# A change to a kernel

A Trainium2 kernel in Tile. Each change is traced through the code before it is run; then its result is given, and at the end why.

## The inputs

From the reference program:

~~~python
D_MODEL = 2048
BATCH = 1
SEQ = 256
DEPTH = 2
N_A = DEPTH // 2
N_B = DEPTH - N_A
POOL_WINDOWS = (2, 4, 8, 16)
N_POOL_GROUPS = len(POOL_WINDOWS)
POOL_GROUP = D_MODEL // N_POOL_GROUPS
N_DIFF_HEADS = D_MODEL // 256
DIFF_HEAD_DIM = D_MODEL // N_DIFF_HEADS // 2
V_HEAD_DIM = 2 * DIFF_HEAD_DIM
ROT_DIM = DIFF_HEAD_DIM // 4
ROPE_THETA = 500000.0
Q_BLOCK = 128
D_FF = -(-8 * D_MODEL // (3 * 256)) * 256
EPS = 1e-6
kernel_name = "yoco_pool_diffattn_hybrid"
_drawn_inputs = setup_inputs
def setup_inputs(seed: int = 0) -> dict:
    key = jax.random.key(seed)
    ks = jax.random.split(key, 20)
    f32 = jnp.float32
    D = D_MODEL
    def gain(k, shape):
        return 1.0 + 0.05 * jax.random.normal(k, shape, f32)
    return {
        "x": jax.random.normal(ks[0], (BATCH, SEQ, D), f32),
        "norm_mix_pre": gain(ks[1], (DEPTH, D)),
        "norm_mix_post": gain(ks[2], (DEPTH, D)),
        "norm_ffn_pre": gain(ks[3], (DEPTH, D)),
        "norm_ffn_post": gain(ks[4], (DEPTH, D)),
        "w_pool": jax.random.normal(ks[5], (N_A, N_POOL_GROUPS, POOL_GROUP, POOL_GROUP), f32) * POOL_GROUP ** -0.5,
        "pool_scale": 1.0 + 0.1 * jax.random.normal(ks[6], (N_A, D), f32),
        "kv_norm": gain(ks[7], (D,)),
        "w_kv": jax.random.normal(ks[8], (D, 2 * D), f32) * D ** -0.5,
        "w_q": jax.random.normal(ks[9], (N_B, D, D), f32) * D ** -0.5,
        "lambda_q1": 0.1 * jax.random.normal(ks[10], (N_B, DIFF_HEAD_DIM), f32),
        "lambda_k1": 0.1 * jax.random.normal(ks[11], (N_B, DIFF_HEAD_DIM), f32),
        "lambda_q2": 0.1 * jax.random.normal(ks[12], (N_B, DIFF_HEAD_DIM), f32),
        "lambda_k2": 0.1 * jax.random.normal(ks[13], (N_B, DIFF_HEAD_DIM), f32),
        "subln_gain": gain(ks[14], (N_B, V_HEAD_DIM)),
        "w_o": jax.random.normal(ks[15], (N_B, D, D), f32) * D ** -0.5,
        "w_ffn_gate": jax.random.normal(ks[16], (DEPTH, D, D_FF), f32) * D ** -0.5,
        "w_ffn_up": jax.random.normal(ks[17], (DEPTH, D, D_FF), f32) * D ** -0.5,
        "w_ffn_down": jax.random.normal(ks[18], (DEPTH, D_FF, D), f32) * D_FF ** -0.5,
    }
def setup_inputs(seed=0):
    import zlib
    import numpy as np
    out = dict(_drawn_inputs(seed))
    spreads = {}
    factors = {}
    for name, (base, spread) in spreads.items():
        noise = np.random.default_rng([zlib.crc32(name.encode()), seed]).standard_normal(out[name].shape)
        drawn = base * np.exp(spread * noise) if base else spread * noise
        out[name] = __import__('jax').numpy.asarray(drawn.astype(out[name].dtype))
    for name, factor in factors.items():
        out[name] = (out[name] * factor).astype(out[name].dtype)
    return out
~~~

## The kernel

This version passes the check below. Parts that the changes do not touch are left out, as marked.

~~~python
import math
from contextlib import ExitStack
import numpy as np
import concourse.bass as bass
import concourse.tile as tile
from concourse import mybir
from concourse.masks import make_identity
from concourse._compat import with_exitstack
F32 = mybir.dt.float32
F32R = mybir.dt.float32r
I32 = mybir.dt.int32
AF = mybir.ActivationFunctionType
ALU = mybir.AluOpType
AX = mybir.AxisListType
PSUM = bass.MemoryType.PSUM
P = 128
D = 2048
S = 256
NT = D // P
DFF = 5632
FT = DFF // P
NH = 8
HD = 128
VD = 256
ROT = 32
CB = 512
KC = 2
AHEAD = 3
RAWS = 11
LEAD = 8
QT = 4
SETS = 4
SLOTS = 68
def seven(i):
    return True
HASTE = 200
WINDOWS = (2, 4, 8, 16)
EPS = 1e-6
SPAN = 144
LAMBDA_INIT = 0.8 - 0.6 * math.exp(-0.3 * 1)
SCALE = HD ** -0.5
MASKED = -1e30
LAM = 5 * NT + 2
NCOL = LAM + 4
RSQRT_SEED = float(0x5F3759DF)
@with_exitstack
def yoco_kernel(ctx: ExitStack, tc: tile.TileContext, ins, out):
    nc = tc.nc
    const = ctx.enter_context(tc.tile_pool(name="const", bufs=1))
    hlp = ctx.enter_context(tc.tile_pool(name="hlp", bufs=SLOTS))
    wp = ctx.enter_context(tc.tile_pool(name="wp", bufs=3))
    tmp = ctx.enter_context(tc.tile_pool(name="tmp", bufs=2))
    tiny = ctx.enter_context(tc.tile_pool(name="tiny", bufs=2))
    dram = ctx.enter_context(tc.tile_pool(name="dram", bufs=1, space=bass.MemoryType.DRAM))
    psm = ctx.enter_context(tc.tile_pool(name="psm", bufs=6, space=PSUM))
    pss = ctx.enter_context(tc.tile_pool(name="pss", bufs=2, space=PSUM))
    count = [0]
    def uid(s):
        count[0] += 1
        return f"{s}_{count[0]}"
    def slot(dtype=F32):
        return hlp.tile([P, 512], dtype, tag="hl", name=uid("hl"))
    def bank():
        return psm.tile([P, 512], F32, tag="mm", name=uid("mm"))
    def side():
        return pss.tile([P, 512], F32, tag="ms", name=uid("ms"))
    def half(tag="h", bufs=4):
        return tmp.tile([P, 256], F32, tag=tag, name=uid(tag), bufs=bufs)
    def small(n, tag, dtype=F32, bufs=2):
        return tiny.tile([P, n], dtype, tag=tag, name=uid(tag), bufs=bufs)
    xrow = [[slot() for _ in range(4)] for _ in range(2)]
    x_in = ins["x"][0]
    for c in range(4):
        for tb in range(2):
            nc.sync.dma_start(xrow[tb][c], x_in[tb * P:(tb + 1) * P, c * CB:(c + 1) * CB])
    band = []
    for i in range(2):
        band.append(slot()[:, :2 * (SPAN + 16)].rearrange("p (g u) -> p g u", g=2))
        nc.sync.dma_start(band[i], ins["band"][:, 2 * i:2 * i + 2, :])
    cols = const.tile([P, NCOL], F32, name="cols")
    nc.gpsimd.dma_start(cols, ins["cols"])
    ident = const.tile([P, P], F32, name="ident")
    make_identity(nc, ident)
    ones = const.tile([P, P], F32, name="ones")
    nc.gpsimd.memset(ones, 1.0)
    eps = const.tile([P, 1], F32, name="eps")
    nc.vector.memset(eps, EPS)
    mask = const.tile([P, 2 * P], F32, name="mask")
# ... lines 89 to 95 left out
    def piece(w, r, c0):
        pieces.append(w[r:r + KC * P, c0:c0 + CB].rearrange("(kt p) n -> p kt n", p=P))
        return len(pieces) - 1
    def plan_block(w, rows, c0):
        for r in range(0, rows, KC * P):
            plan.append(("split", piece(w, r, c0)))
    def plan_plain(w0, c0, w1, c1):
        for r in range(0, D, KC * P):
            for w, c in ((w0, c0), (w1, c1)):
                plan.append(("split", piece(w, r, c)))
    def plan_seven(w, c0, c1):
# ... lines 107 to 109 left out
        def at(r0, c):
            return [piece(w, r0 + i * KC * P, c) for i in range(n)]
# ... lines 112 to 118 left out
        t1 = [("t1", key, i) for i in range(n)]
        early = [("sum", t1[i], b11[i], b12[i], True, False) for i in range(n)]
        early += [("sum", b12[i], b12[i], b22[i], False, False) for i in range(n)]
        place = len(plan)
        for i, e in enumerate(early):
            plan.insert(place - (len(early) - i) - 1, e) if place > 2 * len(early) else plan.append(e)
        t2 = [("sum", b11[i], t1[i], b22[i], False, False) for i in range(n)]
        t4 = [("sum", b21[i], b11[i], b21[i], False, True) for i in range(n)]
        body = []
        body += [("split", b11[i]) for i in range(n)]
# ... lines 129 to 142 left out
    LEFT = (FT - 4 * SETS) // KC
    ORDER = []
# ... lines 145 to 174 left out
    PAIRS = (DFF // CB - 1) // 2
    def plan_ffn(l):
        w_g, w_u = ins["w_ffn_gate"][l], ins["w_ffn_up"][l]
        plan_plain(w_g, 2 * PAIRS * CB, w_u, 2 * PAIRS * CB)
        for i in range(PAIRS):
            for n, w in enumerate((w_g, w_u)):
                if seven(2 * i + n):
                    plan_seven(w, 2 * i * CB, (2 * i + 1) * CB)
                else:
                    plan_plain(w, 2 * i * CB, w, (2 * i + 1) * CB)
        plan_down(ins["w_ffn_down"][l])
# ... lines 186 to 205 left out
    ready = []
# ... lines 207 to 209 left out
    def load_weights(upto):
        while loaded[0] < min(upto, len(by_turn)):
            i = by_turn[loaded[0]]
            raw = wp.tile([P, KC, CB], F32, tag="wr", name=uid("wr"), bufs=RAWS)
            nc.sync.dma_start(raw, pieces[i])
            raws[i] = raw
            loaded[0] += 1
    gate = [None, None]
    def behind(i, ins):
        if gate[i] is not None:
            tc.add_manual_dep(
                ins.ins, gate[i].ins.name,
                mybir.DependencyInfo(mybir.DependencyClass.NoSync, mybir.DependencyReason.DATA), reason="queue")
    def taken(i):
        uses[i] -= 1
        got = raws[i]
        if not uses[i]:
            del raws[i]
        return got
    def stage_weights(upto):
        while len(ready) < upto and staged[0] < len(plan):
            op = plan[staged[0]]
            staged[0] += 1
            for i in (op[1:2] if op[0] == "split" else op[2:4]):
                if isinstance(i, int):
                    load_weights(turns_of[i] + 1)
            if op[0] == "sum":
                _, to, a, b, new, by_dma = op
                if new:
                    raws[to] = wp.tile([P, KC, CB], F32, tag="wr", name=uid("wr"), bufs=RAWS)
                dst, x0, x1 = taken(to), taken(a), taken(b)
                if by_dma:
                    nc.gpsimd.dma_start(dst, x0 if b == to else x1, accum_op=ALU.add)
                else:
                    behind(1, nc.vector.tensor_tensor(out=dst, in0=x0, in1=x1, op=ALU.add))
            else:
                src = taken(op[1])
                wh = wp.tile([P, KC, CB], F32R, tag="wh", name=uid("wh"), bufs=AHEAD + 1)
                wl = wp.tile([P, KC, CB], F32R, tag="wl", name=uid("wl"), bufs=AHEAD + 1)
                behind(0, nc.scalar.copy(wh, src))
                behind(1, nc.vector.tensor_tensor(out=wl, in0=src, in1=wh.bitcast(F32), op=ALU.subtract))
                ready.append((wh, wl))
            load_weights(loaded_for(staged[0]))
    seen = [0]
    met = [0]
    def loaded_for(step):
        while met[0] < step:
            op = plan[met[0]]
            met[0] += 1
            for i in (op[1:2] if op[0] == "split" else op[2:4]):
                if isinstance(i, int):
                    seen[0] = max(seen[0], turns_of[i] + 1)
        return seen[0] + LEAD
    used = [0]
    def take_weights():
        i = used[0]
        used[0] += 1
        got = ready[i]
        ready[i] = None
        return got
    def next_weights():
        stage_weights(used[0] + 1 + AHEAD)
        return take_weights()
    later = []
    def nothing():
        pass
    def run_later(n=1):
        for _ in range(min(n, len(later))):
            later.pop(0)()
    def parts(xs, k, tb):
        if isinstance(xs[k], tuple):
            c = (k % 2) * S + tb * P
            return xs[k][0][:, c:c + P], xs[k][1][:, c:c + P]
        return xs[k][:, tb * P:(tb + 1) * P], xs[k][:, S + tb * P:S + (tb + 1) * P]
    def triple(ps, x, w, j, first, last):
        nc.tensor.matmul(ps, x[0], w[0][:, j, :], start=first, stop=False, skip_group_check=True)
        nc.tensor.matmul(ps, x[0], w[1][:, j, :], start=False, stop=False, skip_group_check=True)
        nc.tensor.matmul(ps, x[1], w[0][:, j, :], start=False, stop=last, skip_group_check=True)
    def group_plain(xs, feed=None, pace=lambda k0: 1, ahead=None):
        ps = [[bank() for _ in range(2)] for _ in range(2)]
        def product(tb, c, k0, w):
            for j in range(KC):
                k = k0 + j
                triple(ps[tb][c], parts(xs, k, tb), w, j, k == 0, k == NT - 1)
# ... lines 294 to 310 left out
        for k0 in range(k1, NT, KC):
            if feed is not None:
                feed(k0)
            for c in range(2):
                w = next_weights()
                for tb in range(2):
                    product(tb, c, k0, w)
                run_later(pace(k0))
        return [[lambda tb=tb, c=c: ps[tb][c] for c in range(2)] for tb in range(2)]
    def group_seven(xs, mix, pace=1):
        x, y = bank(), bank()
        z = v = None
        def product(ps, side_of, first, n=QT):
            for k0 in range(0, n, KC):
                w = next_weights()
                for j in range(KC):
                    triple(ps, side_of(k0 + j), w, j, first and k0 + j == 0, False)
                run_later(pace)
        def keep(ps):
            s = slot()
            with tc.high_priority(offset=HASTE):
                nc.scalar.copy(s, ps)
            return s
        def of(name):
            hi, lo = mix[name]
            return lambda k: (hi[:, k * P:(k + 1) * P], lo[:, k * P:(k + 1) * P])
        product(x, lambda k: parts(xs, k, 0), True)
        u1 = keep(x)
        product(y, lambda k: parts(xs, QT + k, 0), True)
        product(x, of("s2"), False)
        u2 = keep(x)
        z = bank()
        product(z, of("s1"), True)
        d = slot()
        with tc.high_priority(offset=HASTE):
            nc.vector.tensor_tensor(out=d, in0=z, in1=u2, op=ALU.subtract)
        product(x, of("s3"), False)
        u3 = keep(x)
        v = bank()
        product(v, of("s4"), True)
        product(x, lambda k: parts(xs, QT + k, 1), False)
        ps = [[y, v], [x, z]]
        for k0 in range(2 * QT, NT, KC):
            for c in range(2):
                w = next_weights()
                for tb in range(2):
                    for j in range(KC):
                        k = k0 + j
                        triple(ps[tb][c], parts(xs, k, tb), w, j, False, k == NT - 1)
                run_later(pace)
        def sum_of(ps, other, op):
            def get():
                s = slot()
                with tc.high_priority(offset=HASTE):
                    nc.vector.tensor_tensor(out=s, in0=ps, in1=other, op=op)
                return s
            return get
        return [
            [sum_of(y, u1, ALU.add), sum_of(v, d, ALU.add)],
            [lambda: x, sum_of(z, u3, ALU.subtract)],
        ]
    def block_r(xs, done, feed=None, tail=0, ps=None, k_from=0, pace=1):
        fresh = ps is None
        if fresh:
            ps = [bank() for _ in range(2)]
        end = len(xs) - 1
        def product(tb, k0, w):
            for j in range(KC):
                k = k0 + j
                triple(ps[tb], parts(xs, k, tb), w, j, fresh and k == 0, k == end)
        tail *= KC
        for k0 in range(k_from, len(xs) - tail, KC):
            if feed is not None:
                feed(k0)
            w = next_weights()
            for tb in range(2):
                product(tb, k0, w)
            run_later(pace)
        if tail:
            k1 = len(xs) - tail
            ws = []
            stage_weights(used[0] + AHEAD + 1)
            for k0 in range(k1, len(xs), KC):
                if feed is not None:
                    feed(k0)
                ws.append(take_weights())
                product(0, k0, ws[-1])
            done(0, ps[0])
            for i, w in enumerate(ws):
                product(1, k1 + i * KC, w)
                if i + 1 < len(ws):
                    stage_weights(used[0] + i + 1)
            done(1, ps[1])
        else:
            for tb in range(2):
                done(tb, ps[tb])
    def split(dst, src, gain):
        hi, lo = dst[:, :S], dst[:, S:]
        if gain is None:
            i0 = nc.scalar.copy(hi, src)
            i1 = nc.vector.tensor_tensor(out=lo, in0=src, in1=hi.bitcast(F32), op=ALU.subtract)
        else:
            i0 = nc.scalar.mul(hi, src, gain)
            i1 = nc.vector.scalar_tensor_tensor(
                out=lo, in0=src, scalar=gain, in1=hi.bitcast(F32), op0=ALU.mult, op1=ALU.subtract)
        return i0, i1
    def rsqrt(src, scale, base=None, first=False):
        n = src.shape[1]
        a = small(n, "rs_a")
        if base is None:
            nc.vector.tensor_scalar(out=a, in0=src, scalar1=scale, scalar2=EPS, op0=ALU.mult, op1=ALU.add)
        else:
            nc.vector.scalar_tensor_tensor(out=a, in0=src, scalar=scale, in1=base, op0=ALU.mult, op1=ALU.add)
        sd = small(n, "rs_sd")
        i0 = nc.scalar.activation(sd, src, AF.Sqrt, bias=eps if base is None else base, scale=scale)
        y = small(n, "rs_y")
        nc.vector.reciprocal(y, sd)
# ... lines 428 to 436 left out
    def gain_at(c0):
        return lambda k: cols[:, c0 + k:c0 + k + 1]
    mix_pre = [gain_at(0), gain_at(NT)]
    ffn_pre = [gain_at(2 * NT), gain_at(3 * NT)]
    kv_gain = gain_at(4 * NT)
    lam_p = small(2, "lam_p")
    for i in range(2):
        nc.vector.tensor_tensor(
            out=lam_p[:, i:i + 1], in0=cols[:, LAM + 2 * i:LAM + 2 * i + 1],
            in1=cols[:, LAM + 2 * i + 1:LAM + 2 * i + 2], op=ALU.mult)
    ps = side()
    nc.tensor.matmul(ps[:, 0:2], ones, lam_p, start=True, stop=True)
    lam_e = small(2, "lam_e")
    nc.scalar.activation(lam_e, ps[:, 0:2], AF.Exp)
    neg_lam = const.tile([P, 1], F32, name="neg_lam")
    nc.vector.tensor_tensor(out=neg_lam, in0=lam_e[:, 1:2], in1=lam_e[:, 0:1], op=ALU.subtract)
    nc.vector.tensor_scalar(out=neg_lam, in0=neg_lam, scalar1=-LAMBDA_INIT, scalar2=None, op0=ALU.add)
    nc.scalar.activation(small(2, "warm"), lam_e, AF.Sqrt)
    subln = const.tile([P, 2], F32, name="subln")
    nc.vector.tensor_scalar(out=subln, in0=cols[:, 5 * NT:5 * NT + 2], scalar1=1.0 - LAMBDA_INIT, scalar2=None, op0=ALU.mult)
    def on_rows(v):
        rows = [None] * 4
        def load(c):
            if rows[c] is None:
                rows[c] = slot()
            nc.sync.dma_start(rows[c], v[c * CB:(c + 1) * CB].partition_broadcast(P))
        return rows, [lambda c=c: load(c) for c in range(4)]
    def mean_rsqrt(ss, first=False):
        ms = small(1, "ms")
        nc.vector.tensor_reduce(out=ms, in_=ss, axis=AX.X, op=ALU.add)
        return rsqrt(ms, 1.0 / D, None, first)
    def square(src, total):
        nc.scalar.activation(slot(), src, AF.Square, accum_out=total)
    def sums():
        return [small(4, "ss", bufs=4) for _ in range(2)]
    ss = sums()
    for c in range(4):
        square(xrow[0][c], ss[0][:, c:c + 1])
        nc.vector.scalar_tensor_tensor(
            out=slot(), in0=xrow[1][c], scalar=1.0, in1=xrow[1][c], op0=ALU.mult, op1=ALU.mult,
            accum_out=ss[1][:, c:c + 1])
    r = [mean_rsqrt(ss[tb], True) for tb in range(2)]
    bs0, bs1 = [], []
    for i in range(2):
# ... lines 481 to 492 left out
    stage_weights(1)
    scale_rows, loads = on_rows(ins["pool_scale"][0])
    post_rows, more = on_rows(ins["norm_mix_post"][0])
    for i in range(4):
        scale_rows[i], post_rows[i] = slot(), slot()
    loads[0]()
    more[0]()
    xs = [slot(F32R) for _ in range(NT)]
    def windows(k):
        g = k // 4
        ps = side()
        sl = slice((k % 4) * P, (k % 4 + 1) * P)
        nc.tensor.matmul(
            ps[:, :SPAN], xrow[0][g][:, sl], bs0[g], start=True, stop=False, skip_group_check=True)
        nc.tensor.matmul(
            ps[:, P:S], xrow[1][g][:, sl], bs1[g], start=False, stop=True, skip_group_check=True)
        ins = split(xs[k], ps[:, :S], mix_pre[0](k))
        if k == 1:
            gate[:] = ins
    def add(m, r, tb, c, sl=slice(0, CB)):
        return nc.vector.scalar_tensor_tensor(
            out=xrow[tb][c][:, sl], in0=m[tb][c][:, sl], scalar=r[tb],
            in1=xrow[tb][c][:, sl], op0=ALU.mult, op1=ALU.add)
    def residual(m, r, rest, gain, keep=None, full=None):
        xs = [slot(F32R) for _ in range(NT)]
        done = [0]
        def ahead(tb):
            if tb:
                for sl in (slice(0, 256), slice(256, 512)):
                    add(m, r, 1, 0, sl)
            ps = side()
            at = slice(tb * P, (tb + 1) * P)
            for k in range(4):
                nc.tensor.transpose(
                    out=ps[:, k * P:(k + 1) * P], in_=xrow[tb][0][:, k * P:(k + 1) * P], identity=ident)
            for k in range(4):
                hi, lo = xs[k][:, at], xs[k][:, S + tb * P:S + (tb + 1) * P]
                src = ps[:, k * P:(k + 1) * P]
                i0 = nc.scalar.mul(hi, src, gain(k))
                i1 = nc.vector.scalar_tensor_tensor(
                    out=lo, in0=src, scalar=gain(k), in1=hi.bitcast(F32), op0=ALU.mult, op1=ALU.subtract)
                if k == 1:
                    gate[:] = [i0, i1]
            if keep is not None:
                for i in range(2):
                    nc.vector.tensor_copy(
                        keep[i].rearrange("p (j t) -> p j t", j=2)[:, :, at],
                        ps[:, i * S:(i + 1) * S].rearrange("p (j t) -> p j t", j=2))
            for i in range(2 if full is not None else 0):
                if not tb:
                    full.append(slot())
                for j in range(2):
                    nc.scalar.mul(
                        full[i][:, j * S + tb * P:j * S + (tb + 1) * P],
                        ps[:, (2 * i + j) * P:(2 * i + j + 1) * P], gain(2 * i + j))
            if tb:
                behind(1, add(m, r, 0, 1))
                add(m, r, 1, 1)
                done[0] = 2
        def turn(i):
            ps = side()
            for j in range(2):
                k = 2 * i + j
                for tb in range(2):
                    nc.tensor.transpose(
                        out=ps[:, j * S + tb * P:j * S + (tb + 1) * P],
                        in_=xrow[tb][k // 4][:, (k % 4) * P:(k % 4 + 1) * P], identity=ident)
            for j in range(2):
                ins = split(xs[2 * i + j], ps[:, j * S:(j + 1) * S], gain(2 * i + j))
            if i == 0:
                gate[:] = ins
            if keep is not None:
                nc.vector.tensor_copy(keep[i], ps)
            if full is not None and i < QT:
                full.append(slot())
                for j in range(2):
                    nc.scalar.mul(full[i][:, j * S:(j + 1) * S], ps[:, j * S:(j + 1) * S], gain(2 * i + j))
        def feed(k0):
            while done[0] < min(NT // 2, k0 // 2 + 2):
                i = done[0]
                if i == 0:
                    add(m, r, 1, 0, slice(0, 128))
                    add(m, r, 1, 0, slice(128, 256))
                elif i == 1:
                    add(m, r, 1, 0, slice(256, 512))
                if i in (1, 3, 5):
                    c = (i + 1) // 2
                    behind(1, add(m, r, 0, c))
                    add(m, r, 1, c)
                turn(i)
                if i in (1, 2, 3) and rest:
                    behind(1, rest.pop(0)())
                done[0] += 1
        ss2 = sums()
        r_col = []
        def squares(c):
            for tb in range(2):
                square(xrow[tb][c], ss2[tb][:, c:c + 1])
        later[:0] = [nothing, nothing] + [f for c in range(4) for f in (lambda c=c: squares(c), nothing)] + [
            lambda: r_col.extend(mean_rsqrt(ss2[tb]) for tb in range(2)),
        ]
        return xs, feed, r_col, ahead
    def project(blocks, gain_rows, scale_rows=None, feed=None, tail=2, ready=None, sets=None, pool=False):
        m = [[None] * 4 for _ in range(2)]
        ss = sums()
        r = [None, None]
        base = [None, None]
        rest = []
        def finish(c, tb, ps):
            m[tb][c] = slot()
            src = ps
            if scale_rows is not None:
                src = m[tb][c]
                nc.vector.tensor_tensor(out=src, in0=ps, in1=scale_rows[c], op=ALU.mult)
            square(src, ss[tb][:, c:c + 1])
            if c == 2:
                base[tb] = small(1, "base")
                nc.vector.tensor_reduce(out=base[tb], in_=ss[tb][:, :3], axis=AX.X, op=ALU.add)
                nc.vector.tensor_scalar(
                    out=base[tb], in0=base[tb], scalar1=1.0 / D, scalar2=EPS, op0=ALU.mult, op1=ALU.add)
                nc.scalar.activation(small(1, "warm"), base[tb], AF.Sqrt)
            if c == 3:
                r[tb] = rsqrt(ss[tb][:, 3:], 1.0 / D, base[tb], True)
                rest.append(lambda: nc.vector.tensor_tensor(out=m[tb][c], in0=src, in1=gain_rows[c], op=ALU.mult))
                if ready is not None:
                    ready(tb, m, r, rest)
                elif tb == 0:
                    add(m, r, 0, 0)
            else:
                nc.vector.tensor_tensor(out=m[tb][c], in0=src, in1=gain_rows[c], op=ALU.mult)
        if pool:
            for c in range(2):
                block_r(blocks[c], lambda tb, ps: finish(c, tb, ps), lambda k0: feed(c, k0))
            ps = [[bank() for _ in range(2)] for _ in range(2)]
            stage_weights(used[0] + AHEAD + 1)
            ws = []
            def product(tb, c, k0, w):
                xs = blocks[c]
                for j in range(KC):
                    k = k0 + j
                    triple(ps[tb][c - 2], parts(xs, k, tb), w, j, k == 0, k == len(xs) - 1)
            for tb in range(2):
                for c in (2, 3):
                    for k0 in range(0, len(blocks[c]), KC):
                        if tb == 0:
                            feed(c, k0)
                            ws.append(take_weights())
                            product(tb, c, k0, ws[-1])
                        else:
                            product(tb, c, k0, ws.pop(0))
                            if ws:
                                stage_weights(used[0] + 4 - len(ws))
                    finish(c, tb, ps[tb][c - 2])
            return m, r, rest
        if sets is None:
            for c in range(4):
                block_r(blocks[c], lambda tb, ps: finish(c, tb, ps), feed and (lambda k0: feed(c, k0)),
                        tail if c == 3 else 0)
            return m, r, rest
        hs, side_of, loads, midway = sets
        for c in (0, 2):
            loads[c]()
            banks = {}
            def at(name):
                fresh = name not in banks
                if fresh:
                    banks[name] = side() if name == "c" else bank()
                return banks[name], fresh
            home = {"b11": "a", "b21": "y", "t2": "b", "t1": "e", "t3": "c", "b22": "v", "t4": "w"}
            left = iter(range(4 * SETS, FT, KC))
            for step in ORDER:
                if step is None:
                    k0 = next(left)
                    feed(c, k0)
                    w = next_weights()
                    for tb in range(2):
                        for j in range(KC):
                            ps, fresh = at("yw"[tb])
                            triple(ps, parts(hs, k0 + j, tb), w, j, fresh, False)
                else:
                    i, name = step
                    xs = side_of(c, i, name)
                    w = next_weights()
                    for j in range(KC):
                        ps, fresh = at(home[name])
                        triple(ps, xs(j), w, j, fresh, False)
                run_later()
            def total(a, b, op):
                s = slot()
                with tc.high_priority(offset=HASTE):
                    nc.vector.tensor_tensor(out=s, in0=a, in1=b, op=op)
                return s
# ... lines 685 to 689 left out
            u3 = total(banks["c"], u2, ALU.add)
            u2 = None
            loads[c + 1]()
            finish(c, 0, total(banks["y"], u1, ALU.add))
            finish(c, 1, total(banks["w"], u3, ALU.add))
            u1 = None
            ps = [banks["v"], banks["e"]]
            banks.clear()
            if c:
                midway()
            def done(tb, ps):
                finish(c + 1, tb, total(ps, (d, u3)[tb], (ALU.add, ALU.subtract)[tb]))
            block_r(hs, done, lambda k0: feed(c + 1, k0), tail if c else 0, ps, 4 * SETS)
        return m, r, rest
    fed = [0]
    def feed_windows(g, k0):
        if k0 == 0 and g < 3:
            loads[g + 1]()
            more[g + 1]()
        while fed[0] < min(NT, 4 * g + k0 + 4):
            windows(fed[0])
            fed[0] += 1
    m, r, rest = project([xs[4 * g:4 * g + 4] for g in range(4)], post_rows, scale_rows, feed_windows, pool=True)
    def mixes(full):
        n = QT // 2
        made = {}
        def total(name, a, b, op):
            out = made[name] = slot()
            o3 = out.rearrange("p (k t) -> p k t", k=QT)
            for i in range(n):
                nc.vector.tensor_tensor(out=o3[:, 2 * i:2 * i + 2, :], in0=a(i), in1=b(i), op=op)
        def block(half, tb):
            return lambda i: full[half * n + i].rearrange("p (k t) -> p k t", k=2)[:, :, tb * P:(tb + 1) * P]
        def sum_at(name):
            return lambda i: made[name].rearrange("p (k t) -> p k t", k=QT)[:, 2 * i:2 * i + 2, :]
        mix = {}
        def cut(name):
            hi, lo = slot(F32R), slot(F32R)
            nc.scalar.copy(hi, made[name])
            nc.vector.tensor_tensor(out=lo, in0=made[name], in1=hi.bitcast(F32), op=ALU.subtract)
            mix[name] = (hi, lo)
        steps = [
            lambda: total("s1", block(0, 1), block(1, 1), ALU.subtract),
            lambda: total("s2", sum_at("s1"), block(0, 0), ALU.subtract),
            lambda: cut("s2"),
            lambda: total("s4", sum_at("s2"), block(1, 0), ALU.add),
            lambda: cut("s1"),
            lambda: total("s3", block(0, 0), block(0, 1), ALU.subtract),
            lambda: cut("s4"),
            lambda: cut("s3"),
        ]
        return mix, steps
    def put_away():
        rest_at = dram.tile([S, D], F32, tag="rest", name=uid("rest"), bufs=2)
        for tb in range(2):
            for c in range(4):
                nc.gpsimd.dma_start(rest_at[tb * P:(tb + 1) * P, c * CB:(c + 1) * CB], xrow[tb][c])
                xrow[tb][c] = None
        def back():
            for c in range(4):
                for tb in range(2):
                    xrow[tb][c] = slot()
                    nc.gpsimd.dma_start(xrow[tb][c], rest_at[tb * P:(tb + 1) * P, c * CB:(c + 1) * CB])
        return back
    def hidden(xs, feed, r_col, full, ahead):
        ht = [None] * FT
        last = 2 * PAIRS
        back = []
        def turn_block(b, h):
            for i in range(2):
                def turn(i=i):
                    ps = side()
                    for j in range(2):
                        k = 2 * i + j
                        for tb in range(2):
                            nc.tensor.transpose(
                                out=ps[:, j * S + tb * P:j * S + (tb + 1) * P],
                                in_=h[tb][:, k * P:(k + 1) * P], identity=ident)
                    t = ht[4 * b + 2 * i] = slot()
                    nc.scalar.copy(t, ps)
                later.append(turn)
        def gated(src, tb):
            g = slot()
            nc.scalar.activation(g, src, AF.Silu, scale=r_col[tb])
            return g
        def times(src, g, tb):
            h = slot()
            nc.vector.scalar_tensor_tensor(
                out=h, in0=src, scalar=r_col[tb], in1=g, op0=ALU.mult, op1=ALU.mult)
            return h
        mix, steps = mixes(full)
        later.extend(steps)
        hs = [None] * FT
        mixed = [{} for _ in range(SETS)]
        def cut(hi, lo, src):
            nc.scalar.copy(hi, src)
            nc.vector.tensor_tensor(out=lo, in0=src, in1=hi.bitcast(F32), op=ALU.subtract)
        def ht_at(k):
            while ht[k] is None:
                run_later()
            return ht[k]
        def split_hidden(k):
            if hs[k] is None:
                hi, lo = slot(F32R), slot(F32R)
                cut(hi, lo, ht_at(k))
                hs[k] = hs[k + 1] = (hi, lo)
                if k >= 4 * SETS:
                    ht[k] = None
# ... lines 798 to 813 left out
        def set_sums(i):
# ... lines 815 to 819 left out
            def half_of(t, n):
                return t[:, n * S:(n + 1) * S].rearrange("p (k t) -> p k t", k=2)
# ... lines 822 to 829 left out
            cut(hi23, lo23, g)
            hi, lo = made.pop("s1")
            cut(hi[:, S:], lo[:, S:], f[:, :S])
            cut(both[:, :S], both[:, S:], f[:, S:])
            def half_pair(hi, lo, a, b):
                return lambda j: (hi[:, a + j * P:a + (j + 1) * P], lo[:, b + j * P:b + (j + 1) * P])
            made["t2"] = half_pair(hi23, lo23, 0, 0)
            made["t3"] = half_pair(hi23, lo23, S, S)
            made["b22"] = half_pair(both, both, 0, S)
        def side_of(c, i, name):
            if not c:
                if name == "b11":
                    set_blocks(i)
                elif name == "b21":
                    set_sums(i)
                elif name == "t3" and i + 1 < SETS:
                    set_blocks(i + 1)
            got = mixed[i][name]
            if c and name == "t4":
                mixed[i].clear()
            return got
        def feed_hidden(c, k0):
            if not c:
                for k in range(k0, min(FT, k0 + 2 * KC), 2):
                    split_hidden(k)
        def ahead_of_down():
            set_blocks(0)
            split_hidden(4 * SETS)
        out = group_plain(xs, feed, lambda k0: 2 if k0 >= NT // 2 else 1, ahead)
        while not r_col:
            run_later()
        g = [gated(out[tb][0](), tb) for tb in range(2)]
        h = [times(out[tb][1](), g[tb], tb) for tb in range(2)]
        later.append(lambda: back.append(put_away()))
        turn_block(last, h)
        for i in range(PAIRS):
            g = None
            for n in range(2):
                if i == PAIRS - 1 and n == 1:
                    later.extend([nothing] * 16 + [ahead_of_down])
                if seven(2 * i + n):
                    while len(mix) < 4:
                        run_later()
                    out = group_seven(xs, mix)
                else:
                    out = group_plain(xs)
                if n == 0:
                    g = [[None, None], [None, None]]
                    for c in range(2):
                        for tb in range(2):
                            g[tb][c] = gated(out[tb][c](), tb)
                else:
                    for c in range(2):
                        h = [times(out[tb][c](), g[tb][c], tb) for tb in range(2)]
                        turn_block(2 * i + c, h)
        while not back:
            run_later()
        return hs, side_of, feed_hidden, back[0]
    full = []
    xs, feed, r_col, ahead = residual(m, r, rest, ffn_pre[0], full=full)
    hs, side_of, feed_hidden, back = hidden(xs, feed, r_col, full, ahead)
    xs = full = None
    post_rows, loads = on_rows(ins["norm_ffn_post"][0])
    m, r, rest = project(None, post_rows, feed=feed_hidden, sets=(hs, side_of, loads, back))
    xt = [slot() for _ in range(NT // 2)]
    xs, feed, r_col, ahead = residual(m, r, rest, kv_gain, xt)
    xq = [slot(F32R) for _ in range(NT)]
    full_q = []
    def part_of(k):
        return xt[k // 2][:, (k % 2) * S:(k % 2 + 1) * S]
    def fill(i):
        full_q.append(slot())
        for j in range(2):
            nc.scalar.mul(full_q[i][:, j * S:(j + 1) * S], part_of(2 * i + j), mix_pre[1](2 * i + j))
    rope = slot()[:, :4 * ROT].rearrange("p (b a d) -> p b a d", b=2, a=2)
    nc.scalar.dma_start(rope, ins["rope"].rearrange("(b p) a d -> p b a d", p=P))
    def rotated(src, tb):
        row = slot()
        nc.scalar.mul(row, src, r_col[tb])
        top = row.rearrange("p (h d) -> p h d", h=CB // HD)[:, :, :ROT]
        sw = half()[:, :CB // HD * ROT].rearrange("p (h d) -> p h d", h=CB // HD)
        n = ROT // 2
        for to, at in ((slice(0, n), slice(n, ROT)), (slice(n, ROT), slice(0, n))):
            nc.vector.tensor_tensor(
                out=sw[:, :, to], in0=top[:, :, at],
                in1=rope[:, tb, 1, to].unsqueeze(1).to_broadcast([P, CB // HD, n]), op=ALU.mult)
        nc.vector.tensor_tensor(
            out=top, in0=top, in1=rope[:, tb, 0, :].unsqueeze(1).to_broadcast([P, CB // HD, ROT]), op=ALU.mult)
        nc.vector.tensor_tensor(out=top, in0=top, in1=sw, op=ALU.add)
        return row
    def head_of(row, i):
        ps = side()
        for j in range(2):
            for tb in range(2):
                nc.tensor.transpose(
                    out=ps[:, j * S + tb * P:j * S + (tb + 1) * P],
                    in_=row[tb][:, (2 * i + j) * P:(2 * i + j + 1) * P], identity=ident)
        pair = slot()
        nc.scalar.copy(pair, ps)
        return pair
    keys = [None] * NH
    back = []
    def key(h, row, i):
        keys[h] = head_of(row, i)
    mix_q, steps = mixes(full_q)
    for c in range(2):
        if c == 0:
            got = group_plain(xs, feed, lambda k0: 2 if k0 >= NT // 2 else 1, ahead)
            while not r_col:
                run_later()
        else:
            got = group_plain(xs, None, lambda k0: 2)
        for b in range(2):
            row = [rotated(got[tb][b](), tb) for tb in range(2)]
            for i in range(2):
                later.append(lambda h=4 * c + 2 * b + i, row=row, i=i: key(h, row, i))
        if c == 0:
            later.append(lambda: back.append(put_away()))
            for k in range(NT):
                later.append(lambda k=k: split(xq[k], part_of(k), mix_pre[1](k)))
                if k < NT // 2 and k % 2:
                    later.append(lambda i=k // 2: fill(i))
            later.extend(steps)
    attn = [None] * NH
    def softmax(h, q):
        k = keys[h]
        at = []
        for qb in range(2):
            nk = (qb + 1) * P
            sc_ps = side()
            for j in range(2):
                nc.tensor.matmul(
                    sc_ps[:, j * nk:(j + 1) * nk], q[:, j * S + qb * P:j * S + (qb + 1) * P],
                    k[:, j * S:j * S + nk], start=True, stop=True)
            sc = slot()
            sc3 = sc[:, :2 * nk].rearrange("p (j k) -> p j k", j=2)
            nc.vector.scalar_tensor_tensor(
                out=sc3, in0=sc_ps[:, :2 * nk].rearrange("p (j k) -> p j k", j=2), scalar=SCALE,
                in1=mask[:, 2 * P - nk:].unsqueeze(1).to_broadcast([P, 2, nk]), op0=ALU.mult, op1=ALU.add)
            top = small(2, "sm_max")
            nc.vector.tensor_reduce(out=top, in_=sc3, axis=AX.X, op=ALU.max, negate=True)
            tot = small(2, "sm_sum")
            for j in range(2):
                nc.scalar.activation(
                    sc3[:, j, :], sc3[:, j, :], AF.Exp, bias=top[:, j:j + 1], accum_out=tot[:, j:j + 1])
            rec = small(2, "sm_rec")
            nc.vector.reciprocal(rec, tot)
            nc.vector.tensor_tensor(out=rec[:, 1:2], in0=rec[:, 1:2], in1=neg_lam, op=ALU.mult)
            a = half()
            nc.vector.tensor_scalar(
                out=a[:, :nk], in0=sc3[:, 0, :], scalar1=rec[:, 0:1], scalar2=None, op0=ALU.mult)
            nc.vector.scalar_tensor_tensor(
                out=a[:, :nk], in0=sc3[:, 1, :], scalar=rec[:, 1:2], in1=a[:, :nk], op0=ALU.mult, op1=ALU.add)
            at.append(a)
        attn[h] = at
    a_t = [None] * NH
    def turn(h):
        at = attn[h]
        ps = side()
        for i, (qb, kb) in enumerate(((0, 0), (1, 0), (1, 1))):
            nc.tensor.transpose(
                out=ps[:, i * P:(i + 1) * P], in_=at[qb][:, kb * P:(kb + 1) * P], identity=ident)
        a_t[h] = slot()
        nc.scalar.copy(a_t[h][:, :3 * P], ps[:, :3 * P])
    for c in range(2):
        while len(mix_q) < 4 or None in keys[:4 * c]:
            run_later()
        got = group_seven(xq, mix_q)
        for b in range(2):
            row = [rotated(got[tb][b](), tb) for tb in range(2)]
            for i in range(2):
                q = []
                h = 4 * c + 2 * b + i
                later.extend([
                    lambda q=q, row=row, i=i: q.append(head_of(row, i)), nothing,
                    lambda q=q, h=h: softmax(h, q.pop()), nothing,
                    lambda h=h: turn(h),
                ])
    xo = [slot(F32R) for _ in range(NT)]
    o_row = [None] * NH
    def values(h, v):
        hc = slice((h % 2) * VD, (h % 2 + 1) * VD)
        a = a_t[h]
        ps = side()
        nc.tensor.matmul(ps[:, :VD], a[:, 0:P], v[0][:, hc], start=True, stop=True)
        nc.tensor.matmul(ps[:, VD:], a[:, P:2 * P], v[0][:, hc], start=True, stop=False)
        nc.tensor.matmul(ps[:, VD:], a[:, 2 * P:3 * P], v[1][:, hc], start=False, stop=True)
        so = small(2, "o_ss")
        for qb in range(2):
            j = half()
            nc.scalar.activation(j, ps[:, qb * VD:(qb + 1) * VD], AF.Square, accum_out=so[:, qb:qb + 1])
        r = rsqrt(so, 1.0 / VD)
        o = o_row[h] = slot()
        for qb in range(2):
            nc.scalar.mul(o[:, qb * VD:(qb + 1) * VD], ps[:, qb * VD:(qb + 1) * VD], r[:, qb:qb + 1])
    def outputs(h):
        o = o_row[h]
        ps = side()
        for vb in range(2):
            for qb in range(2):
                nc.tensor.transpose(
                    out=ps[:, vb * S + qb * P:vb * S + (qb + 1) * P],
                    in_=o[:, qb * VD + vb * P:qb * VD + (vb + 1) * P], identity=ident)
        for vb in range(2):
            split(xo[2 * h + vb], ps[:, vb * S:(vb + 1) * S], subln[:, vb:vb + 1])
    post_rows, loads = on_rows(ins["norm_mix_post"][1])
    later.extend(loads)
    for b in range(4):
        v = [slot() for _ in range(2)]
        block_r(xs, lambda tb, ps: nc.scalar.mul(v[tb], ps, r_col[tb]), pace=2 if b else 1)
        hs = [2 * b, 2 * b + 1]
        vals = [lambda h=h, v=v: values(h, v) for h in hs]
        outs = [lambda h=h: outputs(h) for h in hs]
        steps = [vals[0], nothing, vals[1], outs[0], nothing, outs[1]]
        if b < 2:
            later[:0] = steps
        else:
            later.extend(steps)
    back[0]()
    m, r, rest = project([xo] * 4, post_rows, tail=4)
    full = []
    xs, feed, r_col, ahead = residual(m, r, rest, ffn_pre[1], full=full)
    hs, side_of, feed_hidden, back = hidden(xs, feed, r_col, full, ahead)
    xs = full = None
    def store(tb, m, r, rest):
        for c in range(4):
            if c == 3:
                rest.pop()()
            add(m, r, tb, c)
            nc.sync.dma_start(out[0, tb * P:(tb + 1) * P, c * CB:(c + 1) * CB], xrow[tb][c])
    post_rows, loads = on_rows(ins["norm_ffn_post"][1])
    project(None, post_rows, feed=feed_hidden, tail=AHEAD + 1, ready=store, sets=(hs, side_of, loads, back))
_ROWS = ["norm_mix_post", "norm_ffn_post", "pool_scale"]
_COLS = [
    "norm_mix_pre", "norm_ffn_pre", "kv_norm", "subln_gain", "lambda_q1", "lambda_k1", "lambda_q2", "lambda_k2",
]
_WEIGHTS = ["w_pool", "w_kv", "w_q", "w_o", "w_ffn_gate", "w_ffn_up", "w_ffn_down"]
# ... lines 1067 to 1088 left out
def kernel(**inputs):
    import concourse.bacc as bacc
    from concourse.bass_utils import run_bass_kernel_spmd
    nc = bacc.Bacc("TRN2", target_bir_lowering=False, num_devices=1, dynamic_dma_scratch_size=2048)
    arrays, aps = {}, {}
    given = {n: inputs[n] for n in ["x"] + _ROWS + _WEIGHTS}
    given["cols"] = np.concatenate([np.asarray(inputs[n]).reshape(-1, P) for n in _COLS]).T
    for name, a in {**given, **_tables()}.items():
        a = np.ascontiguousarray(a)
        arrays[f"in_{name}"] = a
        aps[name] = nc.dram_tensor(f"in_{name}", a.shape, mybir.dt.from_np(a.dtype), kind="ExternalInput").ap()
    out = nc.dram_tensor("out_0", (1, S, D), F32, kind="ExternalOutput").ap()
# ... lines 1101 to 1105 left out
~~~

## The check

Each version is built for the chip and then run in the instruction-level simulator with its race detector on. The run must end, and the outputs must be finite and agree with the reference within bounds. A version can fail by a data race, a semaphore race, a deadlock, NaN or inf, wrong values, a read of memory that it has not written, or a refusal by the build. The simulator fills memory that was never written with NaN and refuses most reads of bytes that still belong to an earlier tile. Tile gives a tile its slot at its first write; tiles of one tag take their slots in the order in which the code first writes them, while other ready work may be reordered; a deadlock over slots is found when the kernel is built.

## Change 1, to the kernel above

~~~diff
--- before.py
+++ after.py
@@ -72,7 +72,7 @@
     x_in = ins["x"][0]
     for c in range(4):
         for tb in range(2):
-            nc.sync.dma_start(xrow[tb][c], x_in[tb * P:(tb + 1) * P, c * CB:(c + 1) * CB])
+            (nc.sync, nc.scalar)[tb].dma_start(xrow[tb][c], x_in[tb * P:(tb + 1) * P, c * CB:(c + 1) * CB])
     band = []
     for i in range(2):
         band.append(slot()[:, :2 * (SPAN + 16)].rearrange("p (g u) -> p g u", g=2))
@@ -369,7 +369,7 @@
             [sum_of(y, u1, ALU.add), sum_of(v, d, ALU.add)],
             [lambda: x, sum_of(z, u3, ALU.subtract)],
         ]
-    def block_r(xs, done, feed=None, tail=0, ps=None, k_from=0, pace=1):
+    def block_r(xs, done, feed=None, tail=0, ps=None, k_from=0, pace=1, hold=None):
         fresh = ps is None
         if fresh:
             ps = [bank() for _ in range(2)]
@@ -400,7 +400,10 @@
                 product(1, k1 + i * KC, w)
                 if i + 1 < len(ws):
                     stage_weights(used[0] + i + 1)
-            done(1, ps[1])
+            if hold is None:
+                done(1, ps[1])
+            else:
+                hold.append(lambda: done(1, ps[1]))
         else:
             for tb in range(2):
                 done(tb, ps[tb])
@@ -451,6 +454,9 @@
     neg_lam = const.tile([P, 1], F32, name="neg_lam")
     nc.vector.tensor_tensor(out=neg_lam, in0=lam_e[:, 1:2], in1=lam_e[:, 0:1], op=ALU.subtract)
     nc.vector.tensor_scalar(out=neg_lam, in0=neg_lam, scalar1=-LAMBDA_INIT, scalar2=None, op0=ALU.add)
+    idle = side()
+    for _ in range(1):
+        nc.tensor.matmul(idle[:, :P], ones, ident, start=True, stop=True)
     nc.scalar.activation(small(2, "warm"), lam_e, AF.Sqrt)
     subln = const.tile([P, 2], F32, name="subln")
     nc.vector.tensor_scalar(out=subln, in0=cols[:, 5 * NT:5 * NT + 2], scalar1=1.0 - LAMBDA_INIT, scalar2=None, op0=ALU.mult)
@@ -513,7 +519,7 @@
         return nc.vector.scalar_tensor_tensor(
             out=xrow[tb][c][:, sl], in0=m[tb][c][:, sl], scalar=r[tb],
             in1=xrow[tb][c][:, sl], op0=ALU.mult, op1=ALU.add)
-    def residual(m, r, rest, gain, keep=None, full=None):
+    def residual(m, r, rest, gain, hold, keep=None, full=None):
         xs = [slot(F32R) for _ in range(NT)]
         done = [0]
         def ahead(tb):
@@ -549,6 +555,9 @@
                 behind(1, add(m, r, 0, 1))
                 add(m, r, 1, 1)
                 done[0] = 2
+            else:
+                for f in hold:
+                    f()
         def turn(i):
             ps = side()
             for j in range(2):
@@ -592,7 +601,7 @@
             lambda: r_col.extend(mean_rsqrt(ss2[tb]) for tb in range(2)),
         ]
         return xs, feed, r_col, ahead
-    def project(blocks, gain_rows, scale_rows=None, feed=None, tail=2, ready=None, sets=None, pool=False):
+    def project(blocks, gain_rows, scale_rows=None, feed=None, tail=2, ready=None, sets=None, pool=False, hold=None):
         m = [[None] * 4 for _ in range(2)]
         ss = sums()
         r = [None, None]
@@ -642,12 +651,15 @@
                             product(tb, c, k0, ws.pop(0))
                             if ws:
                                 stage_weights(used[0] + 4 - len(ws))
-                    finish(c, tb, ps[tb][c - 2])
+                    if tb == 0:
+                        finish(c, tb, ps[tb][c - 2])
+                    else:
+                        hold.append(lambda c=c: finish(c, 1, ps[1][c - 2]))
             return m, r, rest
         if sets is None:
             for c in range(4):
                 block_r(blocks[c], lambda tb, ps: finish(c, tb, ps), feed and (lambda k0: feed(c, k0)),
-                        tail if c == 3 else 0)
+                        tail if c == 3 else 0, hold=hold)
             return m, r, rest
         hs, side_of, loads, midway = sets
         for c in (0, 2):
@@ -699,7 +711,7 @@
                 midway()
             def done(tb, ps):
                 finish(c + 1, tb, total(ps, (d, u3)[tb], (ALU.add, ALU.subtract)[tb]))
-            block_r(hs, done, lambda k0: feed(c + 1, k0), tail if c else 0, ps, 4 * SETS)
+            block_r(hs, done, lambda k0: feed(c + 1, k0), tail if c else 0, ps, 4 * SETS, hold=hold)
         return m, r, rest
     fed = [0]
     def feed_windows(g, k0):
@@ -709,7 +721,8 @@
         while fed[0] < min(NT, 4 * g + k0 + 4):
             windows(fed[0])
             fed[0] += 1
-    m, r, rest = project([xs[4 * g:4 * g + 4] for g in range(4)], post_rows, scale_rows, feed_windows, pool=True)
+    hold = []
+    m, r, rest = project([xs[4 * g:4 * g + 4] for g in range(4)], post_rows, scale_rows, feed_windows, pool=True, hold=hold)
     def mixes(full):
         n = QT // 2
         made = {}
@@ -886,13 +899,15 @@
             run_later()
         return hs, side_of, feed_hidden, back[0]
     full = []
-    xs, feed, r_col, ahead = residual(m, r, rest, ffn_pre[0], full=full)
+    xs, feed, r_col, ahead = residual(m, r, rest, ffn_pre[0], hold, full=full)
     hs, side_of, feed_hidden, back = hidden(xs, feed, r_col, full, ahead)
     xs = full = None
     post_rows, loads = on_rows(ins["norm_ffn_post"][0])
-    m, r, rest = project(None, post_rows, feed=feed_hidden, sets=(hs, side_of, loads, back))
+    hold = []
+    m, r, rest = project(
+        None, post_rows, feed=feed_hidden, tail=4, sets=(hs, side_of, loads, back), hold=hold)
     xt = [slot() for _ in range(NT // 2)]
-    xs, feed, r_col, ahead = residual(m, r, rest, kv_gain, xt)
+    xs, feed, r_col, ahead = residual(m, r, rest, kv_gain, hold, xt)
     xq = [slot(F32R) for _ in range(NT)]
     full_q = []
     def part_of(k):
@@ -995,16 +1010,19 @@
         while len(mix_q) < 4 or None in keys[:4 * c]:
             run_later()
         got = group_seven(xq, mix_q)
+        to_q, to_a, to_t = [], [], []
         for b in range(2):
             row = [rotated(got[tb][b](), tb) for tb in range(2)]
             for i in range(2):
                 q = []
                 h = 4 * c + 2 * b + i
-                later.extend([
-                    lambda q=q, row=row, i=i: q.append(head_of(row, i)), nothing,
-                    lambda q=q, h=h: softmax(h, q.pop()), nothing,
-                    lambda h=h: turn(h),
-                ])
+                to_q.append(lambda q=q, row=row, i=i: q.append(head_of(row, i)))
+                to_a.append(lambda q=q, h=h: softmax(h, q.pop()))
+                to_t.append(lambda h=h: turn(h))
+        later.extend([
+            to_q[0], to_q[1], nothing, to_a[0], to_q[2], nothing, to_a[1], to_q[3], nothing, to_a[2],
+            to_t[0], nothing, to_a[3], to_t[1], nothing, to_t[2], nothing, nothing, to_t[3],
+        ])
     xo = [slot(F32R) for _ in range(NT)]
     o_row = [None] * NH
     def values(h, v):
@@ -1046,9 +1064,10 @@
         else:
             later.extend(steps)
     back[0]()
-    m, r, rest = project([xo] * 4, post_rows, tail=4)
+    hold = []
+    m, r, rest = project([xo] * 4, post_rows, tail=4, hold=hold)
     full = []
-    xs, feed, r_col, ahead = residual(m, r, rest, ffn_pre[1], full=full)
+    xs, feed, r_col, ahead = residual(m, r, rest, ffn_pre[1], hold, full=full)
     hs, side_of, feed_hidden, back = hidden(xs, feed, r_col, full, ahead)
     xs = full = None
     def store(tb, m, r, rest):
~~~

### Trace

1. Hunks in order.
- x load: the `tb=1` quarters of `xrow` now go out on `nc.scalar`.
- `block_r`: new `hold`; in the tail branch `done(1, ps[1])` becomes a stored closure.
- `idle = side()`: one `[128,128]` matmul into a `pss` bank, never read.
- `residual`: takes `hold`; `ahead(0)` calls its closures after the first transposes and splits.
- `project`: takes `hold`; the pool branch stores `finish(2,1)` and `finish(3,1)`; the `block_r` calls of the other two branches pass it.
- The second project also gets `tail=4`.
- Attention: per `c`, four heads' steps are queued as a 19-entry interleaving of `to_q`, `to_a`, `to_t`, in place of 20 entries, five per head. They touch tag `ms` (2 PSUM banks), tag `h` (4 buffers), tag `hl` (68) and the `sm_*` tags.
- Third project: `hold` passed on.

2. x load. Both queues move fp32 between HBM and SBUF without cast or transpose, which is legal there. Readers are ordered after the writes by Tile's dependency tracking, and each target is its own slot. Closed.

3. `idle`. Operands `ones` and `ident` are written by the memset and by `make_identity` before this line. The output is 128 fp32 columns in one bank, with `start=True`. The tile has a writer and no reader, so its release depends only on that matmul. `neg_lam` does not involve it. Closed.

4. Does a held closure see the right variables? In the pool branch `lambda c=c: finish(c, 1, ps[1][c - 2])` binds `c`, and `ps` is not rebound before `return`. In the `sets is None` call, the closure reads the loop's `c`, which is 3 at exit; only `c == 3` has a tail, so only that one is stored. In the sets branch `done` uses `c + 1` with `c = 2` at exit, plus `d` and `u3`, which no printed line resets afterwards. For `c = 0` the tail is 0 and nothing is stored. The last project passes no `hold`, so `store` still runs directly.

5. Is everything from the held finish there before its first reader? `ahead(1)` begins with `add(m, r, 1, 0, sl)`, which needs `r[1]`; `ahead(0)` has run `hold` by then. `rest` receives its second entry there too, and `feed` pops at `i` 2 and 3, giving two pops for two entries. The order of the `ahead` calls in `group_plain` is left out, but no product can precede `ahead(0)`, since `xs[0]` has no writer before it.

6. Banks with `hold`. The pool project writes 4 `mm` tiles, two of them held into `ahead(0)`, which writes only a `ms` bank. The held finishes read the two `mm` banks before `group_plain` needs more than the free ones in code order. Nothing circular there.

7. `tail=4` in the second project: `tail *= KC` gives 8, so the split falls at k = 36 of 44. Four `(wh, wl)` pairs are live, with `bufs=AHEAD + 1` = 4. After product(1, 0) one pair is free and `stage_weights(used + 1)` asks for one. Fits.

8. Attention queue, counted. `group_seven` pops once per weight: seven products of 2 steps, then 4 × 2, so 22. The 19 entries of `c=0` all run during `group_seven` of `c=1`, because the 4 key entries and anything before them went in the 22 pops of `c=0`. So after `c=1`, `later` holds exactly its own 19 entries, then the 4 row loads.

9. Buffers of tag `h` within that list. `half()` has `bufs=4`. Each `softmax` makes two `a` tiles, kept in `attn[h]` until `turn(h)` transposes them. The former order was softmax, nothing, turn, so one head (2 buffers) was open. Now the list is q0, q1, –, a0, q2, –, a1, q3, –, a2, t0, and so on. After a1 all 4 are held. Does a2 before t0 deadlock on its own? The first write of a2's `a` waits for turn 0. Turn 0 needs a `ms` bank after a2's two `sc_ps`. Those are emptied into `sc` without touching `a`, so the banks come free. The transposes on TensorE need nothing from the blocked VectorE write, and the scheduler may take ready work first. With `sm_rec` at 2 buffers, the two halves of a2 also fit. No printed line closes a cycle here.

10. Now the `values` steps, which also take tag `h`: `j = half()` twice per head. In the v loop, `b=0` has `pace=1` and k0 = 0, 2, …, 14, so 8 pops. They are q4, q5, –, a4, q6, –, a5, q7. At that point `at[4]` and `at[5]` hold 4 `a` tiles, and neither turn(4) nor turn(5) has been issued.

11. Then `if b < 2: later[:0] = steps` puts values(0), –, values(1), outputs(0), –, outputs(1) in front of the rest: –, a6, turn(4), ... So in code order the next tag `h` tiles are the `j` of values(0), and the next `ms` tiles are the `ps` of values(0), values(1), outputs(0), outputs(1), a6's two `sc_ps`, and then turn(4)'s `ps`.

12. Can values(0) get its `j`? All four buffers belong to `at[4]` and `at[5]`. They are released only after the transposes of turn(4) and turn(5). The activation `nc.scalar.activation(j, ps..., AF.Square, accum_out=so...)` is therefore blocked.

13. Can turn(4) overtake? Its transposes write a `ms` bank, and tiles of one tag are first written in code order. Ahead of it, values(0) has a bank whose readers are the blocked Square and the `nc.scalar.mul` needing `r` from `so`. values(1) takes the second bank, with its own `j` behind. outputs(0) needs a third, and needs `o_row[0]`, which comes from values(0). Even if a bank were free, outputs(0) cannot write it, so turn(4) does not reach its turn. The cycle is: `j` of values(0) → turn(4) → `ms` order → outputs(0) → values(0).

14. Cross-check against the old order. Eight pops gave q4, –, a4, –, t4, q5, –, a5, leaving 2 buffers held and 2 for `j`. That fits, so the count agrees with the passing version and differs only through the new list.

15. Other places. `a_t[0..3]` are set before values(0..3), and the missing `a_t` of heads 4 to 7 are done by `b=2`, so no None is read. Slot pressure in `hl` from `hold` is a few tiles; the full total depends on left-out lines and is not formed.

16. Weighing. The hold closures, the idle matmul and the queue change come out clean. The attention reordering leaves four tag `h` buffers occupied when values(0) asks for two more, and two-bank `ms` ordering stops the releasing turn from going first. This holds on every schedule. The forecast is a deadlock over slots, found when the kernel is built.

Verdict before the run: it deadlocks (chance of passing: 4 in 100).

### Result

The version deadlocked.

~~~text
DeadlockException: Deadlock detected!
Tile h_2099_8677 (needed by I-8678, InstActivation from kernel.py::1038) is waiting for a slot of tag 'h' of pool 'tmp' (bufs=4); all of that tag's slots are held by h_2055_8511, h_2061_8527, h_2078_8604, h_2084_8620.
Tile wh_2308_9456 (needed by I-9458, InstTensorCopy from kernel.py::249) is waiting for a slot of tag 'wh' of pool 'wp' (bufs=4); all of that tag's slots are held by wh_2273_9338, wh_2276_9356, wh_2279_9374, wh_2294_9414.
Tile wr_2331_9547 (needed by I-9548, InstDMACopy from kernel.py::214) is waiting for a slot of tag 'wr' of pool 'wp' (bufs=11); all of that tag's slots are held by wr_2250_9228, wr_2265_9279, wr_2269_9306, wr_2272_9324, wr_2275_9342, wr_2278_9360, wr_2281_9378, wr_2296_9418, wr_2310_9460, wr_2313_9478, wr_2327_9520.
If the tiles on a line above must be live at the same time, raise bufs= for their tag or give some of them another tag.
  line 1120, in kernel: with tile.TileContext(nc) as tc:
~~~

## Trying a fix

Steps 10 to 13 found it. `h_2099_8677`, needed by `I-8678`, fits the Square scratch `j`; the four `h_` holders fit `at[4]` and `at[5]`. The `wh` and `wr` lines follow. Writing the squares into `o`, overwritten later anyway, removes the request without more memory.

~~~diff
--- before.py
+++ after.py
@@ -1034,9 +1034,9 @@
         nc.tensor.matmul(ps[:, VD:], a[:, 2 * P:3 * P], v[1][:, hc], start=False, stop=True)
         so = small(2, "o_ss")
+        o = o_row[h] = slot()
         for qb in range(2):
-            j = half()
-            nc.scalar.activation(j, ps[:, qb * VD:(qb + 1) * VD], AF.Square, accum_out=so[:, qb:qb + 1])
+            nc.scalar.activation(
+                o[:, qb * VD:(qb + 1) * VD], ps[:, qb * VD:(qb + 1) * VD], AF.Square, accum_out=so[:, qb:qb + 1])
         r = rsqrt(so, 1.0 / VD)
-        o = o_row[h] = slot()
         for qb in range(2):
             nc.scalar.mul(o[:, qb * VD:(qb + 1) * VD], ps[:, qb * VD:(qb + 1) * VD], r[:, qb:qb + 1])
~~~

`values` then takes no tag `h` buffer, so values(0) to outputs(1) drain, and a6 meets turn(4) as a2 meets turn(0), which the build got past. The slot count stays the same; `o` is only held from the Square on, and the `nc.scalar.mul` overwrites it after the sums are read. The remaining risk is a second fault in the third project's `hold` or later, whose pattern matches the earlier projects. Chance of passing: 84 in 100.

The patched version passed the check.

The run confirms that the slot cycle is gone and that no second fault stops the check; it was not run on a chip. It shows nothing of any hunk taken alone. The patch cures the fault and keeps the whole change. Its cost is that `o` takes its `hl` slot at the Square instead of at the `nc.scalar.mul`. That the `wh` and `wr` lines follow from the `h` line is likely, not shown singly.

## Why change 1 failed

The rule that decides is that tiles of one tag are first written in the order of the code, so a releasing step behind a blocked one in another tag cannot free it. It comes from the stated check. Before the change each head's `turn(h)` stood between its own `softmax` and the next head's. The 8 pops of the first value block therefore left two tag `h` buffers free, which is enough for the two `j` tiles of `values(0)`.

On a chip. The build stops while the instructions are being ordered, so no program exists and nothing reaches a chip.

The trace in hindsight. One count is false, without effect on the forecast: step 6 gives the pool project 4 `mm` tiles, but its two `block_r` calls write two each before the last four, so it writes 8. Steps 10 to 13 decided it. The pass of the patched version bears out step 9, since the list with its third softmax before the first turn stays in it. It also shows that the check finds no fault in the hunks that steps 2 to 7 trace, since the split x load, `hold`, `tail=4` and the idle tile stay there; it does not prove each count in those steps. Step 5's order of the `ahead` calls lies in left-out lines of `group_plain`. Step 8's emptying follows from printed lines: `while len(mix_q) < 4` runs every entry up to the last of `steps`, which leaves at most the 4 key entries for 22 pops.

To carry over. When queued steps are interleaved so that more producers run before their consumers, count the tiles still held at every place where other work that takes a tile of the same tag comes before the releasing step. Then check whether the releasing step has to wait for that work, by a dependency or by another tag's first-write order.
